# Two-layer transformer trunk with attention, gated feed-forward and top-two expert routing

A Trainium2 kernel in raw Bass, and a series of changes to it. Each change is traced through the code, then its result is given.

The kernel streams weight units of 2048 columns into 14 slots of `raw`. ScalarE copies each unit to a high half in `whi`, VectorE subtracts to get the low half in `wlo`, and TensorE forms each product with a weight unit from three float32r matmuls. There are `N_DENSE` = 63 dense units, then 8 experts of `PER_EXP` = 42 units each, worked in `EC` = 7 chunks of gate, up and down. Each engine has its own program, and semaphores order them: `loaded`, `hi_rdy`, `lo_rdy` and `w_used` carry the weights, and `m_silu`, `m_h`, `m_tr`, `m_hi` and `m_lo` carry an expert's hidden chunk. An expert's gathered rows lie in columns 0 to `P` of `xth` and `xtl`; columns `P` to `TOK` hold the last hidden chunk and the expert's output, which `scatter` reads during the next expert.

## The inputs

The reference program's inputs, by name, type and shape:

~~~text
x: float32 [1, 256, 1024]
e_w_in: float32 [1, 1024, 2312]
e_b_forget: float32 [1, 8]
e_sinks: float32 [1, 8]
e_w_out: float32 [1, 1024, 1024]
e_ln1_g: float32 [1, 1024]
e_ln1_b: float32 [1, 1024]
e_w_gate: float32 [1, 1024, 2816]
e_w_up: float32 [1, 1024, 2816]
e_w_down: float32 [1, 2816, 1024]
e_ln2_g: float32 [1, 1024]
e_ln2_b: float32 [1, 1024]
o_w_in: float32 [1, 1024, 3072]
o_lambda_q1: float32 [1, 64]
o_lambda_k1: float32 [1, 64]
o_lambda_q2: float32 [1, 64]
o_lambda_k2: float32 [1, 64]
o_subln_g: float32 [1, 128]
o_w_out: float32 [1, 1024, 1024]
o_ln1_g: float32 [1, 1024]
o_ln1_b: float32 [1, 1024]
o_w_router: float32 [1, 1024, 8]
o_w_gate: float32 [1, 8, 1024, 3584]
o_w_up: float32 [1, 8, 1024, 3584]
o_w_down: float32 [1, 8, 3584, 1024]
o_ln2_g: float32 [1, 1024]
o_ln2_b: float32 [1, 1024]
~~~

## The kernel

This version passes the check below. Parts that the changes do not touch are left out, as marked.

~~~python
from contextlib import ExitStack
import numpy as np
import concourse.bass as bass
from concourse import mybir
ALU = mybir.AluOpType
ACT = mybir.ActivationFunctionType
AX_X = mybir.AxisListType.X
F32 = mybir.dt.float32
F32R = mybir.dt.float32r
I32 = mybir.dt.int32
P = 128
D = 1024
TOK = 256
TB = TOK // P
KT = D // P
CHUNK = 64
DH = 64
HEADS = 8
A_Q, A_KV, B_W = 512, 128, 512
D_FF = 2816
N_EXP = 8
D_FFE = 3584
ALPHA = 4.0 ** 0.25
EPS = 1e-5
LAMBDA_INIT = 0.8 - 0.6 * float(np.exp(-0.3))
BIG = 3.0e38
UNIT = 2048
FC = D_FF // 256
EC = D_FFE // 512
U_IN_E, U_OUT, U_FFN, U_IN_O = 10, 4, 3 * FC, 12
K_OUT_E = U_IN_E
K_FFN = K_OUT_E + U_OUT
K_IN_O = K_FFN + U_FFN
K_OUT_O = K_IN_O + U_IN_O
N_DENSE = K_OUT_O + U_OUT
PER_EXP = 6 * EC
SPLIT_AHEAD = 3
N_MOE = N_EXP * PER_EXP
N_PASS1 = N_MOE + SPLIT_AHEAD
DENSE_SLOTS = 7
SLOTS = 14
assert N_DENSE % DENSE_SLOTS == 0 and PER_EXP % SLOTS == 0
assert N_DENSE % SPLIT_AHEAD == 0 and PER_EXP % SPLIT_AHEAD == 0
FFN_ORDER = []
# ... lines 45 to 47 left out
EXP_ORDER = []
# ... lines 49 to 53 left out
C_ID, C_TRI, C_QS, C_IOTA, C_REV, C_TOK, C_END = 0, 128, 384, 388, 516, 524, 526
BIAS_W = 384
B_A, B_B, B_C, B_END = 0, 384, 768, 1152
GROUPS = [("A", 0, 0), ("A", 1, 0), ("B", 0, 0), ("B", 1, 0),
          ("C", 0, 0), ("C", 0, 1), ("C", 1, 0), ("C", 1, 1)]
TR_BEFORE = [0]
for _kind, _qblk, _map in GROUPS:
    TR_BEFORE.append(TR_BEFORE[-1] + (2 * (_qblk + 1) if _kind != "C" or _map == 1 else 0))
WARM_START, WARM_FIRST, WARM_NORM, WARM_HEADS = 9, 26, 16, 8
WARM_ROUTE = (12, 16, 10)
def hidden_after(what, c):
    if what == "up" and c in (0, FC - 1):
        return c
    if what == "down" and c + 1 < FC - 1:
        return c + 1
    return None
def slope(h):
    return 2.0 ** (-(h + 1))
def dense_slot(k):
    if k < N_DENSE:
        return k % DENSE_SLOTS, k // DENSE_SLOTS + 1
    return moe_slot(k - N_DENSE)
def moe_slot(m):
    s = (m + DENSE_SLOTS) % SLOTS
    return s, (N_DENSE // DENSE_SLOTS if s < DENSE_SLOTS else 0) + m // SLOTS + 1
LAST_SLOT = moe_slot(N_MOE - SLOTS)[0]
TAIL_BANKS = (7, 4, 0, 2)
def trunk(nc, x_in, w_dense, w_moe, cst, bias_cst, vec_rows, sinks, b_forget, lam_rows, subln, w_router, out):
    with ExitStack() as ctx:
        def sb(name, shape, dt=F32):
            return ctx.enter_context(nc.sbuf_tensor(name, shape, dt))
        def sem(name):
            return ctx.enter_context(nc.semaphore(name))
# ... lines 87 to 119 left out
        x_rows = nc.dram_tensor("x_rows", (TOK, D), F32, kind="Internal").ap()
# ... lines 121 to 127 left out
        fz = extra[:, 5376:5520].rearrange("p (i n) -> p i n", n=16)
        qo = extra[:, 0:2048].rearrange("p (b t) -> p b t", t=TOK)
        ko = extra[:, 2048:4096].rearrange("p (b t) -> p b t", t=TOK)
        vo = extra[:, 4096:6144].rearrange("p (t n) -> p t n", t=TB)
        S = [extra[:, 6144 + 2048 * i:8192 + 2048 * i].rearrange("p (h n) -> p h n", h=8) for i in range(2)]
        spare = biasb[:, :, :].rearrange("p h n -> p (h n)")
        xg = spare[:, 2048:3072]
        PT2 = [extra[:, 10240 + 2048 * i:12288 + 2048 * i].rearrange("p (k n) -> p k n", k=2) for i in range(2)]
        PT = 2 * PT2 + [None, PT2[0], None, PT2[1]]
        def hidden(c):
            if c < FC - 1:
                return hth[:, :], htl[:, :]
            return (t[:, 0:2, :].rearrange("p k n -> p (k n)") for t in (xth, xtl))
        gb_extra = extra[:, 12288:14336].rearrange("p (i n) -> p i n", i=2)
        gb_last = raw[:, LAST_SLOT * UNIT:(LAST_SLOT + 1) * UNIT].rearrange("p (i n) -> p i n", i=2)
        xo = raw[:, (LAST_SLOT + 1) * UNIT:(LAST_SLOT + 2) * UNIT].rearrange("p (t n) -> p t n", t=TB)
        bias = work[:, 0:B_END]
        wr_raw = extra[:, 5712:5776].rearrange("p (k n) -> p k n", n=8)
        sub_g = work[:, B_END:B_END + 128]
        lam_in = extra[:, 5520:5712].rearrange("p (i n) -> p i n", n=DH)
        lam_in2 = biasb[:, 0, 0:DH]
        ohot = work[:, 1024:1280].rearrange("p (t s) -> p t s", t=TB)
        def out_half(t, nn):
            return t[:, 4 - 4 * nn:8 - 4 * nn, P:TOK]
        def expert_hidden(c, f):
            if c < EC - 1:
                return hth[:, f * P:(f + 1) * P], htl[:, f * P:(f + 1) * P]
            return xth[:, f, P:TOK], xtl[:, f, P:TOK]
        def expert_hidden_all(c):
            if c < EC - 1:
                return [t[:, :].rearrange("p (k n) -> p k n", k=4) for t in (hth, htl)]
            return [t[:, 0:4, P:TOK] for t in (xth, xtl)]
        def out_bank(nn):
            return ps[5 + nn][:, :].rearrange("p (k n) -> p k n", k=4)
        rt = [htmp[:, 16 * i:16 * i + 16].rearrange("p (t n) -> p t n", t=TB) for i in range(16)]
        r1 = [htmp[:, 256 + 2 * i:258 + 2 * i] for i in range(8)]
        ident = con[:, C_ID:C_ID + 128]
        tri = con[:, C_TRI:C_TRI + 128]
        ones = con[:, C_TRI + 128:C_TRI + 256]
        iota = con[:, C_IOTA:C_IOTA + 128]
        revidx = con[:, C_REV:C_REV + 8]
        ps = [ctx.enter_context(nc.psum_tensor(f"ps{i}", [P, 512], F32)) for i in range(8)]
        loaded = [sem(f"loaded{i}") for i in range(SLOTS)]
        c_in = sem("consts_in")
        x_here = [sem(f"x_block{tb}_in") for tb in range(TB)]
# ... lines 173 to 245 left out
        OUT_BANKS = [(0,), (1,), (2,), (3,), None, (0, 1), None, (2, 3)]
        def prob_banks(g):
            return (0, 1) if g == 3 else (6, 7)
        def tile_of(t, i):
            if t == 1:
                return i % 2, i // 2, (2, 3, 0, 1)[i]
            return i // 2, i % 2, i
        BETWEEN = [{4: [("scores", 0, 4)], 5: [("turn", 0, 0), ("scores", 1, 0)],
# ... lines 254 to 258 left out
        def heads_in_psum(qblk):
            return [ps[OUT_BANKS[5 + 2 * qblk][h // 4]][:, (h % 4) * P:(h % 4) * P + P] for h in range(8)]
        VALUE_ORDER = (0, 1, 2, 3, 5, 7)
        SCORE_ORDER = (0, 2, 1, 3, 4, 6, 5, 7)
        def score_at(h):
            return ps[2 * (h % 2) + h // 4], (h // 2 % 2) * 256
        def unit(t, j):
            return t[:, j % SPLIT_AHEAD, :]
        def as_cols(t, j):
            return unit(t, j).rearrange("p (k n) -> p k n", k=KT)
        def as_rows(t, j):
            return unit(t, j).rearrange("p (k n) -> p k n", k=2)
        def as_half(t, j):
            return unit(t, j).rearrange("p (k n) -> p k n", k=4)
        def yb(tb, n):
            return ps[4 + 2 * tb + n]
        block = ctx.enter_context(nc.Block())
        @block.sync
        def _(sp):
            def load(src, s):
                sp.dma_start(raw[:, s * UNIT:(s + 1) * UNIT], src).then_inc(loaded[s], 16)
# ... lines 280 to 285 left out
            for m in range(SLOTS):
# ... lines 287 to 292 left out
                else:
                    sp.wait_ge(lo_rdy, N_DENSE + m - 2 * DENSE_SLOTS + 1)
                load(w_moe[m], moe_slot(m)[0])
            with sp.Fori(0, N_EXP - 1) as e:
                for j in range(PER_EXP):
                    sp.wait_ge(lo_rdy, e * PER_EXP + (N_DENSE + j + 1))
                    load(w_moe[e * PER_EXP + (SLOTS + j)], moe_slot(SLOTS + j)[0])
            for m in range(SLOTS + (N_EXP - 1) * PER_EXP, N_MOE):
                sp.wait_ge(lo_rdy, N_DENSE + m - SLOTS + 1)
                load(w_moe[m], moe_slot(m)[0])
            def store(n):
                for tb in range(TB):
                    sp.wait_ge(src_rdy, 9 + 2 * n + tb)
                    sp.dma_start(out[0, tb * P:(tb + 1) * P, :], xo[:, tb, :]).then_inc(stored, 16)
# ... lines 307 to 309 left out
            with sp.If(more > 0):
# ... lines 311 to 313 left out
                with sp.Fori(N_EXP, 2 * N_EXP - 1) as e:
                    for j in range(PER_EXP):
                        sp.wait_ge(lo_rdy, e * PER_EXP + (N_DENSE + j + 1))
                        load(w_moe[(e - N_EXP) * PER_EXP + (SLOTS + j)], moe_slot(SLOTS + j)[0])
                for m in range(SLOTS + (N_EXP - 1) * PER_EXP, N_PASS1):
                    sp.wait_ge(lo_rdy, N_DENSE + N_MOE + m - SLOTS + 1)
                    load(w_moe[m], moe_slot(m)[0])
                store(1)
# ... lines 322 to 325 left out
        def _(pool):
# ... lines 327 to 337 left out
            def gather_rows(n):
                pool.wait_ge(ix_rdy, n)
                pool.wait_ge(ga_ps, n)
                pool.indirect_dma_start(out=xg, out_offset=None, in_=x_rows[:, :],
                                        in_offset=bass.IndirectOffsetOnAxis(ap=slot_tok[:, 0:1], axis=0),
                                        bounds_check=TOK - 1, oob_is_err=False).then_inc(ga_in, 16)
            pool.wait_ge(xr_out, 32)
            for n in range(1, N_EXP):
                gather_rows(n)
            pool.wait_ge(lo_rdy, N_DENSE + N_MOE - SLOTS + 1)
            pool.dma_start(gb_last, vec_rows[3].partition_broadcast(P)).then_inc(gb_in, 16)
            pool.wait_ge(flag_rdy, 1)
            more = pool.value_load(flag[0:1, 0:1], min_val=0, max_val=1)
            with pool.If(more > 0):
                for n in range(N_EXP, 2 * N_EXP + 1):
                    gather_rows(n)
                pool.wait_ge(lo_rdy, N_DENSE + N_MOE + N_PASS1)
                pool.dma_start(gb_last, vec_rows[3].partition_broadcast(P)).then_inc(gb_in, 16)
            with pool.Else():
                pool.nop()
        @block.tensor
        def _(pe):
            mm = pe.matmul
            def three(o, lh, ll, rh, rl, start, stop):
                mm(o, lh, rh, start=start, stop=False)
                mm(o, lh, rl, start=False, stop=False)
                return mm(o, ll, rh, start=False, stop=stop)
            def keep_warm(n, bank, tile=ident):
                for _ in range(n):
                    mm(ps[bank][:, 0:P], tile, tile, start=True, stop=True)
# ... lines 368 to 388 left out
            def to_rows(k, bank):
                h, l = as_cols(whi, k), as_cols(wlo, k)
                for b in range(2):
                    for kt in range(KT):
                        c = slice(b * P, b * P + P)
                        r = three(ps[bank][:, b * TOK:(b + 1) * TOK], h[:, kt, c], l[:, kt, c],
                                  xth[:, kt, :], xtl[:, kt, :], kt == 0, kt == KT - 1)
                return r
            def to_cols(k, bank, n, blocks=range(TB)):
                h, l = as_cols(whi, k), as_cols(wlo, k)
                for tb in blocks:
                    for kt in range(KT):
                        t = slice(tb * P, tb * P + P)
                        r = three(ps[bank][:, tb * 256:tb * 256 + n], xth[:, kt, t], xtl[:, kt, t],
                                  h[:, kt, 0:n], l[:, kt, 0:n], kt == 0, kt == KT - 1)
                return r
            def project(k0, kinds):
                g = 0 if k0 == 0 else 4
                seen = 0 if k0 == 0 else U_IN_E
                for i, width in enumerate(kinds):
# ... lines 409 to 412 left out
                    r = to_cols(k, 4 + i % 2, width) if width else to_rows(k, 4 + i % 2)
                    r.then_inc(w_used, 1)
                    if k == 3:
                        cumulate()
# ... lines 417 to 498 left out
            def mix(k, tb, first, last, lh, ll):
# ... lines 500 to 505 left out
                if tb == 1:
                    r.then_inc(w_used, 1)
                elif last:
                    r.then_inc(sum_rdy, 1)
            def out_rows(k0, u, tb):
                pe.wait_ge(lo_rdy, k0 + u + 1)
                mix(k0 + u, tb, u == 0, u == U_OUT - 1,
                    lambda r2, tb: xth[:, 2 * u + r2, tb * P:(tb + 1) * P],
                    lambda r2, tb: xtl[:, 2 * u + r2, tb * P:(tb + 1) * P])
# ... lines 515 to 541 left out
            def down(c, tb, k):
                h, l = hidden(c)
                mix(k, tb, c == 0, c == FC - 1,
                    lambda r2, tb: h[:, r2 * TOK + tb * P:r2 * TOK + (tb + 1) * P],
                    lambda r2, tb: l[:, r2 * TOK + tb * P:r2 * TOK + (tb + 1) * P])
# ... lines 547 to 553 left out
            for i, (what, c) in enumerate(FFN_ORDER):
# ... lines 555 to 568 left out
                else:
                    if what == "gate" and c >= 2:
                        pe.wait_ge(f_h, c - 1)
                    r = to_rows(k, (0 if what == "gate" else 2) + c % 2)
                    r.then_inc(w_used, 1)
            turn(3)
            project(K_IN_O, 8 * [None] + 4 * [256])
# ... lines 576 to 604 left out
            def find_rows(n):
                pe.wait_ge(oh_rdy, n + 1)
                pe.wait_ge(oht_rdy, n + 1)
                for tb in range(TB):
                    r = mm(ps[7][:, 256:257], ohot[:, tb, :], con[:, C_TOK + tb:C_TOK + tb + 1],
                           start=tb == 0, stop=tb == TB - 1)
                r.then_inc(ix_ps, 1)
            def turn_rows(n):
                pe.wait_ge(ga_in, n * 16)
                for kt in range(KT):
                    bank = ps[1 if kt < 4 else 3]
                    r = pe.transpose(bank[:, (kt % 4) * P:(kt % 4) * P + P], xg[:, kt * P:(kt + 1) * P], ident)
                r.then_inc(ga_ps, 1)
            def scatter(n, tb):
# ... lines 619 to 621 left out
                for nn in range(2):
# ... lines 623 to 627 left out
                    mm(bank[:, :], ohot_t[:, tb * P:(tb + 1) * P], out_half(xtl, nn),
                       start=False, stop=True).then_inc(sc_ps, 1)
            def scatter_last(n, nn):
                if nn == 0:
                    pe.wait_ge(oht_rdy, n + 1)
# ... lines 633 to 646 left out
            def expert(e, last=False):
                def hidden_t(c):
                    pe.wait_ge(m_h, e * EC + (c + 1))
                    if c == 0:
                        pe.wait_ge(sc_acc, e * 4 + 4)
                    for i in range(4):
                        r = pe.transpose(ps[4][:, i * P:(i + 1) * P], htmp[:, i * P:(i + 1) * P], ident)
                    r.then_inc(m_tr, 1)
                def down(c, half, j, r2, n):
                    hh, hl = expert_hidden(c, 2 * half + r2)
                    cc = slice(n * 512, n * 512 + 512)
                    return three(ps[5 + n][:, :], hh, hl, as_rows(whi, j)[:, r2, cc], as_rows(wlo, j)[:, r2, cc],
                                 c == 0 and half == 0 and r2 == 0, c == EC - 1 and half == 1 and r2 == 1)
                for j, (what, c, half) in enumerate(EXP_ORDER):
                    if j == 0:
                        pe.wait_ge(ga_lo, e + 1)
                    pe.wait_ge(lo_rdy, e * PER_EXP + (N_DENSE + j + 1))
                    if what == "down":
                        if half == 0:
                            pe.wait_ge(m_lo, e * EC + (c + 1))
                        if last and c == EC - 1:
                            if half == 1:
                                for n in range(2):
# ... lines 670 to 675 left out
                                    if n == 0:
                                        r.then_inc(y_half, 1)
                                r.then_inc(w_used, 2)
                            continue
                        for r2 in range(2):
                            for n in range(2):
                                r = down(c, half, j, r2, n)
                    else:
                        bank = ps[(0 if what == "gate" else 2) + c % 2]
                        h, l = as_half(whi, j), as_half(wlo, j)
                        for i in range(4):
                            kt = 4 * half + i
                            r = three(bank[:, :], xth[:, kt, 0:P], xtl[:, kt, 0:P], h[:, i, :], l[:, i, :],
                                      kt == 0, kt == KT - 1)
                    r.then_inc(w_used, 1)
                    if j == 1:
                        scatter(e, 0)
# ... lines 693 to 726 left out
        def _(act):
            A = act.activation
            def hi(wait, used, j, slot):
                act.wait_ge(loaded[slot], wait)
                if used is not None:
                    act.wait_ge(w_used, used)
                A(unit(whi, j), raw[:, slot * UNIT:(slot + 1) * UNIT], ACT.Copy).then_inc(hi_rdy, 1)
            def split(k):
                s, n = dense_slot(k)
                hi(16 * n, k - SPLIT_AHEAD + 1 if k >= SPLIT_AHEAD else None, k, s)
            def splits(k):
                if k + 2 not in (K_FFN, K_IN_O, N_DENSE):
                    split(k + SPLIT_AHEAD)
            def turned(t, tiles=range(4)):
                for i in tiles:
                    tb, half, bank = tile_of(t, i)
                    act.wait_ge(xt_ps, 4 * t + i + 1)
                    A(xth[:, 4 * half:4 * half + 4, tb * P:(tb + 1) * P],
                      ps[bank][:, :].rearrange("p (k n) -> p k n", k=4), ACT.Copy).then_inc(xth_rdy, 1)
            chained = [0]
            def link(r):
                chained[0] += 1
                r.then_inc(act_self, 1)
                act.wait_ge(act_self, chained[0])
            def root(i, v, n):
                A(std[:, i, 0:v.shape[1]], v, ACT.Sqrt, bias=eps[:, 0:1], scale=1.0 / n).then_inc(std_rdy, 1)
            def norm_mean(n, tb):
                st = stats[:, tb, :]
                for h in range(2):
                    act.wait_ge(added, 4 * n + 2 * tb + h + 1)
                    r = A(spare[:, h * 512:(h + 1) * 512], acc[:, tb, h * 512:(h + 1) * 512], ACT.Copy,
                          accum_out=st[:, h:h + 1])
                link(r)
                link(A(st[:, 2:3], st[:, 1:2], ACT.Copy, scale=-1.0 / D))
                A(st[:, 3:4], st[:, 0:1], ACT.Identity, bias=st[:, 2:3], scale=-1.0 / D).then_inc(mean_rdy, 1)
            def norm_root(n, tb):
                st = stats[:, tb, :]
                act.wait_ge(mean_rdy, 2 * n + tb + 1)
                link(A(spare[:, 1024:2048], acc[:, tb, :], ACT.Square, bias=st[:, 3:4], accum_out=st[:, 4:5]))
                root(tb, st[:, 4:5], D)
            def norm(k, n, t):
                A(stats[:, 0, 5:6], eps[:, 0:1], ACT.Sqrt)
                norm_mean(n, 0)
                norm_root(n, 0)
                norm_mean(n, 1)
                norm_root(n, 1)
                turned(t)
                split(k - 1 + SPLIT_AHEAD)
            def exps(g):
                act.wait_ge(neg_rdy, g + 1)
                nk = P * (GROUPS[g][1] + 1)
                for h in range(8):
                    A(S[g % 2][:, h, 0:nk], S[g % 2][:, h, 0:nk], ACT.Exp, bias=negm[:, g % 2, h:h + 1],
                      accum_out=sm[:, g % 4, h:h + 1]).then_inc(e_rdy, 1)
                if GROUPS[g][0] == "A":
                    A(den[:, g % 2, :], den[:, g % 2, :], ACT.Exp).then_inc(snk_exp, 1)
# ... lines 783 to 792 left out
            def between(layer, i):
                for what, g, _ in BETWEEN[layer].get(i, ()):
                    if what == "scores":
                        exps(g)
                    if what == "turn":
                        probs_out(g)
            def even_end():
                turned(1, (0, 1))
                exps(3)
                split(U_IN_E - 1 + SPLIT_AHEAD)
                probs_out(3)
                turned(1, (2, 3))
            def evac_even(i):
                b = ps[4 + i % 2][:, :].rearrange("p (b t) -> p b t", b=2)
                act.wait_ge(w_used, i + 1)
                if i == 0:
                    A(ve[:, :, 0:A_KV], b[:, :, 0:A_KV], ACT.Copy)
# ... lines 810 to 823 left out
            def evac_odd(i):
                b = ps[4 + i % 2][:, :].rearrange("p (b t) -> p b t", b=2)
                act.wait_ge(w_used, K_IN_O + i + 1)
                if i >= 8:
                    r = A(vo[:, :, (i - 8) * 256:(i - 7) * 256], b, ACT.Copy)
# ... lines 829 to 844 left out
            for k in range(N_DENSE):
# ... lines 846 to 851 left out
                if K_FFN <= k < K_IN_O:
                    what, c = FFN_ORDER[k - K_FFN]
                    if what == "up":
                        act.wait_ge(w_used, k + 1)
                        if c:
                            act.wait_ge(f_lo, c)
                        A(htmp[:, :], ps[c % 2][:, :], ACT.Silu).then_inc(f_silu, 1)
                    n = hidden_after(what, c)
                    if n is not None:
                        act.wait_ge(w_used, k + 1)
                        act.wait_ge(f_h, n + 1)
                        A(list(hidden(n))[0], htmp[:, :], ACT.Copy).then_inc(f_hi, 1)
                if k == K_IN_O - 1:
                    norm(k, 1, 3)
# ... lines 866 to 885 left out
                if k == K_OUT_O - 1:
                    A(stats[:, 0, 5:6], eps[:, 0:1], ACT.Sqrt)
                    for tb in range(TB):
                        act.wait_ge(o_ps, VALUE_ORDER.index(5 + 2 * tb) + 1)
                        for h, o in enumerate(heads_in_psum(tb)):
                            r = A(spare[:, (8 * tb + h) * P:(8 * tb + h + 1) * P], o, ACT.Square,
                                  accum_out=var[:, tb, h:h + 1])
                        r.then_inc(sq_rdy, 1)
                        act.wait_ge(var_rdy, tb + 1)
                        root(tb, var[:, tb, :], P)
                        turned(4, (2 * tb, 2 * tb + 1))
            act.wait_ge(top_v, 1)
            A(r1[3], r1[2], ACT.Exp).then_inc(top_s, 1)
            act.wait_ge(flag_rdy, 1)
            A(xth[:, :, P:TOK], iota.unsqueeze(1).to_broadcast([P, 8, P]), ACT.Copy, scale=0.0).then_inc(ye_rdy, 1)
            A(ohot_t[:, :], con[:, 0:256], ACT.Copy, scale=0.0).then_inc(oht_rdy, 1)
            def gathered(n):
                for q in range(2):
                    act.wait_ge(ga_ps, n + 1)
                    r = A(xth[:, 4 * q:4 * q + 4, 0:P], ps[1 + 2 * q][:, :].rearrange("p (k n) -> p k n", k=4), ACT.Copy)
                r.then_inc(ga_hi, 1)
            def hidden_hi(e, c):
                act.wait_ge(m_tr, e * EC + (c + 1))
                A(expert_hidden_all(c)[0], ps[4][:, :].rearrange("p (k n) -> p k n", k=4), ACT.Copy).then_inc(m_hi, 1)
            def expert(e, last=False):
                for j, (what, c, half) in enumerate(EXP_ORDER):
                    s, n = moe_slot(j + SPLIT_AHEAD)
                    if j == PER_EXP - 4:
                        hidden_hi(e, EC - 1)
                    if j == PER_EXP - 1:
                        if last:
                            act.wait_ge(y_half, 1)
                            A(out_half(xth, 0), out_bank(0), ACT.Copy).then_inc(ye_rdy, 1)
                        act.wait_ge(w_used, e * PER_EXP + (N_DENSE + j + 1))
                        for nn in range(1 if last else 0, 2):
                            A(out_half(xth, nn), out_bank(nn), ACT.Copy).then_inc(ye_rdy, 1)
                    if j < PER_EXP - 3 or not last:
                        hi(e * (16 * (PER_EXP // SLOTS)) + 16 * n, e * PER_EXP + (N_DENSE + j + 1), j, s)
                    if j == 6:
                        act.wait_ge(oht_ps, e + 1)
                        A(ohot_t[:, :], ps[7][:, 0:256], ACT.Copy).then_inc(oht_rdy, 1)
                    if (what, half) == ("up", 1):
                        act.wait_ge(w_used, e * PER_EXP + (N_DENSE + j + 1))
                        A(htmp[:, :], ps[c % 2][:, :], ACT.Silu).then_inc(m_silu, 1)
                    if (what, half) == ("gate", 1) and c:
                        hidden_hi(e, c - 1)
                    if j == PER_EXP - 3 and not last:
                        gathered(e + 1)
                    if j == PER_EXP - 3 and last:
                        A(stats[:, 1, 5:6], eps[:, 0:1], ACT.Sqrt)
            gathered(0)
            A(r1[3], r1[3], ACT.Silu)
            with act.Fori(0, N_EXP - 1) as e:
                expert(e)
            expert(N_EXP - 1, True)
            for tb in range(TB):
                norm_root(3, tb)
            more = act.value_load(flag[0:1, 0:1], min_val=0, max_val=1)
            with act.If(more > 0):
                for j in range(SPLIT_AHEAD):
                    s, n = moe_slot(N_MOE + j)
                    hi(16 * n, N_DENSE + N_MOE + j - SPLIT_AHEAD + 1, j, s)
                A(r1[3], r1[3], ACT.Silu)
                gathered(N_EXP)
                with act.Fori(N_EXP, 2 * N_EXP) as e:
                    expert(e)
                A(stats[:, 1, 5:6], eps[:, 0:1], ACT.Sqrt)
                for tb in range(TB):
                    norm_root(4, tb)
# ... lines 955 to 957 left out
        def _(dve):
            chained = [0]
            def link(r):
                chained[0] += 1
                r.then_inc(dve_self, 1)
                dve.wait_ge(dve_self, chained[0])
            def lo(count, j, slot):
                dve.wait_ge(hi_rdy, count)
                dve.tensor_tensor(unit(wlo, j), raw[:, slot * UNIT:(slot + 1) * UNIT],
                                  unit(whi, j).bitcast(F32), ALU.subtract).then_inc(lo_rdy, 1)
            def split(k):
                lo(k + 1, k, dense_slot(k)[0])
            def splits(k):
                if k + 2 not in (K_FFN, K_IN_O, N_DENSE):
                    split(k + SPLIT_AHEAD)
            def turned(t, tiles=range(4)):
                for i in tiles:
                    tb, half, bank = tile_of(t, i)
                    part = (slice(None), slice(4 * half, 4 * half + 4), slice(tb * P, (tb + 1) * P))
                    dve.wait_ge(xth_rdy, 4 * t + i + 1)
                    dve.tensor_tensor(xtl[part], ps[bank][:, :].rearrange("p (k n) -> p k n", k=4),
                                      xth[part].bitcast(F32), ALU.subtract).then_inc(xtl_rdy, 1)
            def score_max(g):
# ... lines 981 to 985 left out
                for i, h in enumerate(SCORE_ORDER):
                    dve.wait_ge(s_ps, 4 * g + i // 2 + 1)
                    bank, c0 = score_at(h)
                    dve.tensor_tensor_reduce(
# ... lines 990 to 993 left out
                        op0=ALU.subtract if kind == "B" else ALU.add, op1=ALU.max,
                        accum_out=mx[:, g % 2, h:h + 1]).then_inc(s_max, 1)
                dve.wait_ge(s_max, 8 * g + 8)
                if kind == "A":
                    link(dve.scalar_tensor_tensor(out=negm[:, g % 2, :], in0=mx[:, g % 2, :], scalar=-1.0,
                                                  in1=snk[:, 1, :], op0=ALU.mult, op1=ALU.min))
                    dve.tensor_tensor(den[:, g % 2, :], snk[:, 0, :], negm[:, g % 2, :], ALU.add).then_inc(neg_rdy, 1)
                else:
                    dve.tensor_scalar(negm[:, g % 2, :], mx[:, g % 2, :], -1.0, None, ALU.mult).then_inc(neg_rdy, 1)
# ... lines 1003 to 1015 left out
            def combine(g):
# ... lines 1017 to 1023 left out
                for h in range(8):
                    dve.scalar_tensor_tensor(out=S[0][:, h, 0:nk], in0=S[1][:, h, 0:nk], scalar=ratio[:, h:h + 1],
                                             in1=S[0][:, h, 0:nk], op0=ALU.mult, op1=ALU.add).then_inc(combined, 1)
                link(dve.reciprocal(rec[:, qblk, :], sm[:, g % 4 - 1, :]))
                dve.tensor_tensor(den[:, qblk, :], rec[:, qblk, :], rec[:, qblk, :], ALU.mult)
            def head_norm(qblk):
                dve.wait_ge(sq_rdy, qblk + 1)
                dve.tensor_tensor(var[:, qblk, :], var[:, qblk, :], den[:, qblk, :], ALU.mult).then_inc(var_rdy, 1)
            def head_norm_end(qblk):
                dve.wait_ge(std_rdy, 5 + qblk)
                link(dve.reciprocal(std[:, qblk, :], std[:, qblk, :]))
                link(dve.tensor_tensor(std[:, qblk, :], std[:, qblk, :], rec[:, qblk, :], ALU.mult))
                for h, o in enumerate(heads_in_psum(qblk)):
                    r = dve.scalar_tensor_tensor(out=acc[:, qblk, h * P:(h + 1) * P], in0=o,
                                                 scalar=std[:, qblk, h:h + 1], in1=sub_g,
                                                 op0=ALU.mult, op1=ALU.mult)
                r.then_inc(src_rdy, 1)
            def between(layer, i):
                for what, g, _ in BETWEEN[layer].get(i, ()):
                    if what == "scores":
                        score_max(g)
                    if what == "values" and layer == 0:
                        head_out(g)
            def even_end():
                score_max(3)
                turned(1, (0, 1))
                head_out(2)
                split(U_IN_E - 1 + SPLIT_AHEAD)
                head_out(3)
                turned(1, (2, 3))
            def odd_end():
                head_norm(0)
                head_norm_end(0)
                turned(4, (0, 1))
                split(K_OUT_O - 1 + SPLIT_AHEAD)
                head_norm(1)
                head_norm_end(1)
                turned(4, (2, 3))
            def norm_sum(k, n, tb):
                if tb == 0:
                    dve.wait_ge(sum_rdy, n + 1)
                else:
                    dve.wait_ge(w_used, k + 1)
                for h in range(2):
                    c = slice(h * 512, h * 512 + 512)
                    dve.scalar_tensor_tensor(out=acc[:, tb, c], in0=x[:, tb, c], scalar=ALPHA,
                                             in1=yb(tb, h)[:, :], op0=ALU.mult, op1=ALU.add).then_inc(added, 1)
            def norm_end(n, tb, roots, gb):
                if tb == 0:
                    dve.wait_ge(gb_in, 16 * (n + 1))
                dve.wait_ge(mean_rdy, 2 * n + tb + 1)
                link(dve.scalar_tensor_tensor(out=x[:, tb, :], in0=acc[:, tb, :], scalar=stats[:, tb, 3:4],
                                              in1=gb[:, 0, :], op0=ALU.add, op1=ALU.mult))
                dve.wait_ge(std_rdy, roots + tb + 1)
                link(dve.reciprocal(std[:, tb, 0:1], std[:, tb, 0:1]))
                dve.scalar_tensor_tensor(out=x[:, tb, :], in0=x[:, tb, :], scalar=std[:, tb, 0:1],
                                         in1=gb[:, 1, :], op0=ALU.mult, op1=ALU.add).then_inc(src_rdy, 1)
            def norm(k, n, roots, t):
                norm_sum(k, n, 0)
                norm_end(n, 0, roots, gb_extra)
                norm_sum(k, n, 1)
                norm_end(n, 1, roots, gb_extra)
                turned(t)
                split(k - 1 + SPLIT_AHEAD)
            dve.memset(htmp[:, 0:P], 0.0).then_inc(zeroed, 1)
            link(dve.memset(eps[:, :], EPS))
            dve.wait_ge(c_in, 16)
            turned(0)
            split(0)
            split(1)
            split(2)
            for k in range(N_DENSE):
                if k < U_IN_E:
                    between(0, k)
                if K_IN_O <= k < K_OUT_O:
                    between(1, k - K_IN_O)
                if k == K_FFN - 1:
                    norm(k, 0, 0, 2)
                if K_FFN <= k < K_IN_O:
                    what, c = FFN_ORDER[k - K_FFN]
                    if what == "up":
                        dve.wait_ge(f_silu, c + 1)
                        dve.tensor_tensor(htmp[:, :], htmp[:, :], ps[2 + c % 2][:, :], ALU.mult).then_inc(f_h, 1)
                    n = hidden_after(what, c)
                    if n is not None:
                        h, l = hidden(n)
                        dve.wait_ge(f_hi, n + 1)
                        dve.tensor_tensor(l, htmp[:, :], h.bitcast(F32), ALU.subtract).then_inc(f_lo, 1)
                if k == K_IN_O - 1:
                    norm(k, 1, 2, 3)
# ... lines 1114 to 1117 left out
                if k == 1:
# ... lines 1119 to 1122 left out
                    dve.tensor_tensor_reduce(out=htmp[:, DH:2 * DH], in0=lam_in[:, 2, :], in1=lam_in2, scale=1.0,
                                             scalar=0.0, op0=ALU.mult, op1=ALU.add, accum_out=lam[:, 1:2]).then_inc(lam_v, 1)
                    dve.wait_ge(lam_s, 1)
                    link(dve.tensor_tensor(lam[:, 2:3], lam[:, 1:2], lam[:, 0:1], ALU.subtract))
# ... lines 1127 to 1134 left out
                    dve.wait_ge(fg_s, 1)
                    dve.tensor_scalar(fz[:, 3, :], fz[:, 2, :], 1.0, None, ALU.add).then_inc(fg_v, 1)
                    dve.wait_ge(fg_v, 2)
                    link(dve.tensor_scalar(fz[:, 5, :], fz[:, 3, :], -1.0, None, ALU.add))
# ... lines 1139 to 1173 left out
            def over(a):
                return a.unsqueeze(2).to_broadcast([P, TB, 8])
            def pick_top(src, m, k1, oh):
                link(dve.tensor_reduce(m, src, AX_X, ALU.max))
                link(dve.tensor_tensor(eq, src, over(m), ALU.is_equal))
                link(dve.tensor_tensor(cand, eq, rev_b, ALU.mult))
                link(dve.tensor_reduce(k1, cand, AX_X, ALU.max))
                link(dve.tensor_tensor(oh, cand, over(k1), ALU.is_equal))
            dve.wait_ge(lg_ps, 1)
            dve.tensor_copy(lgt[:, :], ps[0][0:8, 0:TOK]).then_inc(lgt_rdy, 1)
            dve.wait_ge(lg_ps, 2)
            link(dve.tensor_copy(lg, ps[2][:, 0:16].rearrange("p (t n) -> p t n", t=TB)))
# ... lines 1186 to 1188 left out
            link(dve.tensor_tensor(r1[2], r1[1], r1[0], ALU.subtract))
            dve.tensor_tensor(chosen, oh1, oh2, ALU.add).then_inc(sel_rdy, 1)
            link(dve.memset(gates[:, :, 0:1], 0.0))
            dve.memset(posm[:, :, 16:17], -1.0).then_inc(top_v, 1)
# ... lines 1193 to 1208 left out
            def expert_out_lo(n, last):
                for nn in range(2):
                    dve.wait_ge(ye_rdy, 2 * n + (nn + 2))
                    r = dve.tensor_tensor(out_half(xtl, nn), out_bank(nn), out_half(xth, nn).bitcast(F32), ALU.subtract)
                    if nn == 1:
                        r.then_inc(yl_rdy, 1)
                    elif last:
                        r.then_inc(y_first, 1)
                        scattered_last(N_EXP, 0)
            def one_hot(n, e):
                for tb in range(TB):
                    r = dve.tensor_scalar(ohot[:, tb, :], iota, posm[:, tb, bass.ds(e, 1)], None, ALU.is_equal)
                r.then_inc(oh_rdy, 1)
            def gathered(n):
                dve.wait_ge(ga_hi, n + 1)
                for q in range(2):
                    part = (slice(None), slice(4 * q, 4 * q + 4), slice(0, P))
                    r = dve.tensor_tensor(xtl[part], ps[1 + 2 * q][:, :].rearrange("p (k n) -> p k n", k=4),
                                          xth[part].bitcast(F32), ALU.subtract)
                r.then_inc(ga_lo, 1)
            def scattered(n, tb):
                for nn in range(2):
                    i = 2 * tb + nn
                    o = acc[:, tb, nn * 512:(nn + 1) * 512]
                    dve.wait_ge(sc_ps, n * 4 + (i + 1))
                    dve.scalar_tensor_tensor(out=o, in0=ps[7 if i % 2 == 0 else 4][:, :],
                                             scalar=gates[:, tb, bass.ds(n, 1)], in1=o,
                                             op0=ALU.mult, op1=ALU.add).then_inc(sc_acc, 1)
            def scattered_last(n, nn):
                for tb in range(TB):
                    o = acc[:, tb, nn * 512:(nn + 1) * 512]
                    dve.wait_ge(tail_ps, 4 * (n // N_EXP - 1) + 2 * nn + tb + 1)
                    dve.scalar_tensor_tensor(out=o, in0=ps[TAIL_BANKS[2 * nn + tb]][:, :],
                                             scalar=gates[:, tb, n:n + 1], in1=o, op0=ALU.mult, op1=ALU.add,
                                             accum_out=stats[:, tb, nn:nn + 1]).then_inc(tail_acc, 1)
            def hidden_lo(e, c):
                dve.wait_ge(m_hi, e * EC + (c + 1))
                h, l = expert_hidden_all(c)
                dve.tensor_tensor(l, ps[4][:, :].rearrange("p (k n) -> p k n", k=4), h.bitcast(F32),
                                  ALU.subtract).then_inc(m_lo, 1)
            def expert(e, last=False):
                for j, (what, c, half) in enumerate(EXP_ORDER):
                    if j == 1:
                        scattered(e, 0)
                    if j == 3:
                        scattered(e, 1)
                    if j == PER_EXP - 4:
                        hidden_lo(e, EC - 1)
                    if j == PER_EXP - 1:
                        expert_out_lo(e, last)
                    if j < PER_EXP - 3 or not last:
                        lo(e * PER_EXP + (N_DENSE + j + SPLIT_AHEAD + 1), j, moe_slot(j + SPLIT_AHEAD)[0])
                    if (what, half) == ("up", 1):
                        dve.wait_ge(m_silu, e * EC + (c + 1))
                        dve.tensor_tensor(htmp[:, :], htmp[:, :], ps[2 + c % 2][:, :], ALU.mult).then_inc(m_h, 1)
                    if j == 6 and not last:
                        dve.wait_ge(oht_ps, e + 1)
                        one_hot(e + 1, e + 1)
                    if j == 9 and not last:
                        dve.wait_ge(ix_ps, e + 1)
                        dve.tensor_copy(slot_tok[:, :], ps[7][:, 256:257]).then_inc(ix_rdy, 1)
                    if (what, half) == ("gate", 1) and c:
                        hidden_lo(e, c - 1)
                    if j == PER_EXP - 3 and not last:
                        gathered(e + 1)
            one_hot(0, 0)
            dve.wait_ge(ye_rdy, 1)
            dve.tensor_scalar(xtl[:, :, P:TOK], iota.unsqueeze(1).to_broadcast([P, 8, P]), 0.0, None,
                              ALU.mult).then_inc(yl_rdy, 1)
            gathered(0)
            def last_norm(n):
                dve.wait_ge(gb_in, 16 * (n + 1))
                for tb in range(TB):
                    dve.wait_ge(tail_acc, 4 * (n - 2) - 1 + tb)
                    dve.tensor_scalar(stats[:, tb, 3:4], stats[:, tb, 0:1], stats[:, tb, 1:2], -1.0 / D,
                                      ALU.add, ALU.mult).then_inc(mean_rdy, 1)
                for tb in range(TB):
                    dve.wait_ge(mean_rdy, 2 * n + tb + 1)
                    r = dve.scalar_tensor_tensor(out=xo[:, tb, :], in0=acc[:, tb, :], scalar=stats[:, tb, 3:4],
                                                 in1=gb_last[:, 0, :], op0=ALU.add, op1=ALU.mult)
                link(r)
                for tb in range(TB):
                    dve.wait_ge(std_rdy, 2 * n + 2 + tb + 1)
                    link(dve.reciprocal(std[:, tb, 0:1], std[:, tb, 0:1]))
                    dve.scalar_tensor_tensor(out=xo[:, tb, :], in0=xo[:, tb, :], scalar=std[:, tb, 0:1],
                                             in1=gb_last[:, 1, :], op0=ALU.mult, op1=ALU.add).then_inc(src_rdy, 1)
            with dve.Fori(0, N_EXP - 1) as e:
                expert(e)
# ... lines 1297 to 1337 left out
def col_units(w):
    n = w.shape[1] // 256
    return w.reshape(KT, P, n, 256).transpose(2, 1, 0, 3).reshape(n, P, UNIT)
def row_units(w):
    n = w.shape[0] // 256
    return w.reshape(n, 2, P, D).transpose(0, 2, 1, 3).reshape(n, P, UNIT)
# ... lines 1344 to 1369 left out
def kernel(**inputs):
# ... lines 1371 to 1391 left out
    args = [nc.dram_tensor(k, v.shape, mybir.dt.from_np(v.dtype), kind="ExternalInput").ap()
            for k, v in arrays.items()]
    out = nc.dram_tensor("out", (1, TOK, D), F32, kind="ExternalOutput").ap()
# ... lines 1395 to 1398 left out
~~~

## The check

Each version is built for the chip and then run in the instruction-level simulator with its race detector on. The run must end, and the outputs must be finite and agree with the reference within bounds. A version can fail by a data race (a PSUM bank conflict among them), a semaphore race, a deadlock, NaN or inf, wrong values, a read of memory that it has not written, or a refusal by the build. The simulator fills memory that was never written with NaN and refuses most reads of bytes that still belong to an earlier tile.

## Change 1, to the kernel above

This one passes the check and is taken as given; some later changes start from it.

~~~diff
--- before.py
+++ after.py
@@ -1241,6 +1241,9 @@
                     dve.scalar_tensor_tensor(out=o, in0=ps[TAIL_BANKS[2 * nn + tb]][:, :],
                                              scalar=gates[:, tb, n:n + 1], in1=o, op0=ALU.mult, op1=ALU.add,
                                              accum_out=stats[:, tb, nn:nn + 1]).then_inc(tail_acc, 1)
+            def gated(e, c):
+                dve.wait_ge(m_silu, e * EC + (c + 1))
+                dve.tensor_tensor(htmp[:, :], htmp[:, :], ps[2 + c % 2][:, :], ALU.mult).then_inc(m_h, 1)
             def hidden_lo(e, c):
                 dve.wait_ge(m_hi, e * EC + (c + 1))
                 h, l = expert_hidden_all(c)
~~~

## Change 2, on top of change 1

~~~diff
--- before.py
+++ after.py
@@ -904,12 +904,17 @@
                     act.wait_ge(ga_ps, n + 1)
                     r = A(xth[:, 4 * q:4 * q + 4, 0:P], ps[1 + 2 * q][:, :].rearrange("p (k n) -> p k n", k=4), ACT.Copy)
                 r.then_inc(ga_hi, 1)
+            def gated(e, j, c):
+                act.wait_ge(w_used, e * PER_EXP + (N_DENSE + j + 1))
+                A(htmp[:, :], ps[c % 2][:, :], ACT.Silu).then_inc(m_silu, 1)
             def hidden_hi(e, c):
                 act.wait_ge(m_tr, e * EC + (c + 1))
                 A(expert_hidden_all(c)[0], ps[4][:, :].rearrange("p (k n) -> p k n", k=4), ACT.Copy).then_inc(m_hi, 1)
             def expert(e, last=False):
                 for j, (what, c, half) in enumerate(EXP_ORDER):
                     s, n = moe_slot(j + SPLIT_AHEAD)
+                    if (what, half, c) == ("up", 1, EC - 1):
+                        gated(e, j, c)
                     if j == PER_EXP - 4:
                         hidden_hi(e, EC - 1)
                     if j == PER_EXP - 1:
@@ -924,9 +929,8 @@
                     if j == 6:
                         act.wait_ge(oht_ps, e + 1)
                         A(ohot_t[:, :], ps[7][:, 0:256], ACT.Copy).then_inc(oht_rdy, 1)
-                    if (what, half) == ("up", 1):
-                        act.wait_ge(w_used, e * PER_EXP + (N_DENSE + j + 1))
-                        A(htmp[:, :], ps[c % 2][:, :], ACT.Silu).then_inc(m_silu, 1)
+                    if (what, half) == ("up", 1) and c < EC - 1:
+                        gated(e, j, c)
                     if (what, half) == ("gate", 1) and c:
                         hidden_hi(e, c - 1)
                     if j == PER_EXP - 3 and not last:
@@ -1059,6 +1063,9 @@
                 head_norm(1)
                 head_norm_end(1)
                 turned(4, (2, 3))
+            def negated_mean(tb):
+                dve.tensor_scalar(stats[:, tb, 3:4], stats[:, tb, 0:1], stats[:, tb, 1:2], -1.0 / D,
+                                  ALU.add, ALU.mult).then_inc(mean_rdy, 1)
             def norm_sum(k, n, tb):
                 if tb == 0:
                     dve.wait_ge(sum_rdy, n + 1)
@@ -1067,7 +1074,10 @@
                 for h in range(2):
                     c = slice(h * 512, h * 512 + 512)
                     dve.scalar_tensor_tensor(out=acc[:, tb, c], in0=x[:, tb, c], scalar=ALPHA,
-                                             in1=yb(tb, h)[:, :], op0=ALU.mult, op1=ALU.add).then_inc(added, 1)
+                                             in1=yb(tb, h)[:, :], op0=ALU.mult, op1=ALU.add,
+                                             accum_out=stats[:, tb, h:h + 1]).then_inc(added, 1)
+                dve.wait_ge(added, 4 * n + 2 * tb + 2)
+                negated_mean(tb)
             def norm_end(n, tb, roots, gb):
                 if tb == 0:
                     dve.wait_ge(gb_in, 16 * (n + 1))
@@ -1084,7 +1094,8 @@
                 norm_sum(k, n, 1)
                 norm_end(n, 1, roots, gb_extra)
                 turned(t)
-                split(k - 1 + SPLIT_AHEAD)
+                if k < N_DENSE - 1:
+                    split(k - 1 + SPLIT_AHEAD)
             dve.memset(htmp[:, 0:P], 0.0).then_inc(zeroed, 1)
             link(dve.memset(eps[:, :], EPS))
             dve.wait_ge(c_in, 16)
@@ -1255,15 +1266,16 @@
                         scattered(e, 0)
                     if j == 3:
                         scattered(e, 1)
+                    if (what, half, c) == ("up", 1, EC - 1):
+                        gated(e, c)
                     if j == PER_EXP - 4:
                         hidden_lo(e, EC - 1)
                     if j == PER_EXP - 1:
                         expert_out_lo(e, last)
                     if j < PER_EXP - 3 or not last:
                         lo(e * PER_EXP + (N_DENSE + j + SPLIT_AHEAD + 1), j, moe_slot(j + SPLIT_AHEAD)[0])
-                    if (what, half) == ("up", 1):
-                        dve.wait_ge(m_silu, e * EC + (c + 1))
-                        dve.tensor_tensor(htmp[:, :], htmp[:, :], ps[2 + c % 2][:, :], ALU.mult).then_inc(m_h, 1)
+                    if (what, half) == ("up", 1) and c < EC - 1:
+                        gated(e, c)
                     if j == 6 and not last:
                         dve.wait_ge(oht_ps, e + 1)
                         one_hot(e + 1, e + 1)
~~~

The change runs the last chunk's `gated` before the weight split on both engines, adds sums and `negated_mean` to VectorE's `norm_sum`, and makes VectorE's `norm` skip `split` at `k == N_DENSE - 1`. Two things are to be checked: whether `stats` and `mean_rdy` have one ordered producer per norm, and whether every `wlo` unit counted by `lo_rdy` is still produced.

ScalarE's `norm_mean` still waits for `added` at `4 * n + 2 * tb + h + 1`, writes `accum_out=st[:, h:h + 1]`, then column 3 with one `mean_rdy`. VectorE's `norm_sum` now writes the same two sums, raises `added` twice, and waits for `4 * n + 2 * tb + 2`. `negated_mean` then reads columns 0 and 1, writes column 3 and raises `mean_rdy` again.

For tb = 0 ScalarE may start writing column 0 at 4n + 1, and VectorE reads it at 4n + 2. Both counts come from VectorE's own instructions, and no ScalarE semaphore stands between. The read of `stats` is unordered against ScalarE's write. `mean_rdy` also rises four times per norm, where waits at `2 * n + tb + 1` allow for two.

`splits` passes over `k + 2` equal to `N_DENSE`: k = 61, unit 64. The guarded `split(k - 1 + SPLIT_AHEAD)` at k = 62 names unit 64 as well, while ScalarE's `norm` keeps its `split`. Where `norm` is called at k = 62, in lines left out, VectorE loses that low half and one `lo_rdy` increment. This second fault belongs to k = 62; VectorE's first norm, at k = 13, already meets the race on `stats`.

Verdict: it fails with a data race.

Result: the version failed with a data race.

~~~text
RaceCondition: Single-core race (core 0)
READ(stats) without proper synchronization with prior op WRITE(stats) which is Activation instruction #90, but this READ is only synchronized with Activation instructions through #88.
Prior Instruction I-6953 : ACT Activation wait:S[norm_input_ready]>=1 out=[dt.float32@biasb_set:[[3072, 128], [1, 512]], dt.float32@stats_set:[[12, 128], [1, 1]]] in=[dt.float32@acc_set:[[2048, 128], [1, 512]], 0, 1, 0] func=ActivationFunctionType.Copy 
[cut]
~~~

## Change 3, on top of change 1

~~~diff
--- before.py
+++ after.py
@@ -904,12 +904,17 @@
                     act.wait_ge(ga_ps, n + 1)
                     r = A(xth[:, 4 * q:4 * q + 4, 0:P], ps[1 + 2 * q][:, :].rearrange("p (k n) -> p k n", k=4), ACT.Copy)
                 r.then_inc(ga_hi, 1)
+            def gated(e, j, c):
+                act.wait_ge(w_used, e * PER_EXP + (N_DENSE + j + 1))
+                A(htmp[:, :], ps[c % 2][:, :], ACT.Silu).then_inc(m_silu, 1)
             def hidden_hi(e, c):
                 act.wait_ge(m_tr, e * EC + (c + 1))
                 A(expert_hidden_all(c)[0], ps[4][:, :].rearrange("p (k n) -> p k n", k=4), ACT.Copy).then_inc(m_hi, 1)
             def expert(e, last=False):
                 for j, (what, c, half) in enumerate(EXP_ORDER):
                     s, n = moe_slot(j + SPLIT_AHEAD)
+                    if (what, half, c) == ("up", 1, EC - 1):
+                        gated(e, j, c)
                     if j == PER_EXP - 4:
                         hidden_hi(e, EC - 1)
                     if j == PER_EXP - 1:
@@ -1255,15 +1260,16 @@
                         scattered(e, 0)
                     if j == 3:
                         scattered(e, 1)
+                    if (what, half, c) == ("up", 1, EC - 1):
+                        gated(e, c)
                     if j == PER_EXP - 4:
                         hidden_lo(e, EC - 1)
                     if j == PER_EXP - 1:
                         expert_out_lo(e, last)
                     if j < PER_EXP - 3 or not last:
                         lo(e * PER_EXP + (N_DENSE + j + SPLIT_AHEAD + 1), j, moe_slot(j + SPLIT_AHEAD)[0])
-                    if (what, half) == ("up", 1):
-                        dve.wait_ge(m_silu, e * EC + (c + 1))
-                        dve.tensor_tensor(htmp[:, :], htmp[:, :], ps[2 + c % 2][:, :], ALU.mult).then_inc(m_h, 1)
+                    if (what, half) == ("up", 1) and c < EC - 1:
+                        gated(e, c)
                     if j == 6 and not last:
                         dve.wait_ge(oht_ps, e + 1)
                         one_hot(e + 1, e + 1)
~~~

The change adds a ScalarE `gated` call before `hi` for chunk `EC - 1`, keeps ScalarE's inline Silu for every chunk, and moves VectorE's multiply for that chunk ahead of `lo`. Two things are to be checked: whether VectorE's wait on `m_silu` ahead of `lo` can always be met, and whether `htmp` receives one Silu and `m_silu` one increment per chunk.

Let j be the step of ("up", 1) with c = 6. ScalarE's `gated` waits for `w_used` at `e * PER_EXP + (N_DENSE + j + 1)`, TensorE's use of unit j, which needs `lo_rdy` at that same count. VectorE's `lo` in step i serves unit i + 3, so step j - 3 supplied it. ScalarE raises `m_silu` to 7 in the first expert without step j's `lo`, and VectorE's wait ahead of `lo` can be met.

ScalarE's inline test remains `if (what, half) == ("up", 1):`, with no bound on c. At c = 6 it also holds in step j, after `hi`. Two Silus therefore write all of `htmp` from `ps[0]`, both waiting for one `w_used` count, which the second finds already reached.

The `hi` between them waits on `loaded` and `w_used`, and neither tells that the first Silu has finished. Between chunks `hidden_hi(e, c - 1)` waits on `m_tr`; here no such wait exists. The second write of `htmp` is unordered against the first, and against VectorE's multiply that the first `m_silu` releases. The eighth `m_silu` per expert distorts only later waits.

Verdict: it fails with a data race.

Result: the version failed with a data race.

~~~text
RaceCondition: Single-core race (core 0)
WRITE(htmp) without proper synchronization with prior op WRITE(htmp) which is Activation instruction #346, but this WRITE is only synchronized with Activation instructions through #342.
Prior Instruction I-7638 : ACT Activation wait:S[w_used]>=R[Activation_tmp_7635] out=[dt.float32@htmp_set:[[512, 128], [1, 512]]] in=[dt.float32@ps0_set:[[512, 128], [1, 512]], 0, 1, 0] func=ActivationFunctionType.Silu  update:S[expert_silu]++1
Current Instruction I-7643 : ACT Activation wait:S[w_used]>=R[Activation_tmp_7635] out=[dt.float32@htmp_set:[[512, 128], [1, 512]]] in=[dt.float32@ps0_set:[[512, 128], [1, 512]], 0, 1, 0] func=ActivationFunctionType.Silu  update:S[expert_silu]++1
~~~

## Change 4, on top of change 1

~~~diff
--- before.py
+++ after.py
@@ -1255,15 +1255,16 @@
                         scattered(e, 0)
                     if j == 3:
                         scattered(e, 1)
+                    if (what, half, c) == ("up", 1, EC - 1):
+                        gated(e, c)
                     if j == PER_EXP - 4:
                         hidden_lo(e, EC - 1)
                     if j == PER_EXP - 1:
                         expert_out_lo(e, last)
                     if j < PER_EXP - 3 or not last:
                         lo(e * PER_EXP + (N_DENSE + j + SPLIT_AHEAD + 1), j, moe_slot(j + SPLIT_AHEAD)[0])
-                    if (what, half) == ("up", 1):
-                        dve.wait_ge(m_silu, e * EC + (c + 1))
-                        dve.tensor_tensor(htmp[:, :], htmp[:, :], ps[2 + c % 2][:, :], ALU.mult).then_inc(m_h, 1)
+                    if (what, half) == ("up", 1) and c < EC - 1:
+                        gated(e, c)
                     if j == 6 and not last:
                         dve.wait_ge(oht_ps, e + 1)
                         one_hot(e + 1, e + 1)
~~~

The change makes VectorE run the last chunk's multiply through `gated` before that step's `lo`, leaving the other chunks after `lo` and ScalarE's order as it was. Two things are to be checked: whether ScalarE can reach the Silu that raises `m_silu` without the `lo_rdy` increment now behind it, and whether each chunk is multiplied into `htmp` exactly once before `hidden_lo` needs it.

Let j be the step of ("up", 1) with c = 6. ScalarE's `hi` there waits on `loaded[slot]` and on `w_used` at `e * PER_EXP + (N_DENSE + j + 1)`; the Silu waits for the same `w_used` count. TensorE takes unit j at that count of `lo_rdy`, supplied in VectorE's step j - 3, because `lo` in step i serves unit i + 3. The load of unit j + 3 needs `lo_rdy` only for the unit 14 places before it.

Step j's `lo` waits on `hi_rdy`, and that `hi` waits on `w_used` for unit j, so TensorE never needed this `lo` to finish unit j. The order `hi`, Silu, multiply, `lo` closes no circle.

`c < EC - 1` sends chunks 0 to 5 to the later call, and the equality sends chunk 6 to the earlier one. That makes seven multiplies and seven `m_h` per expert, each behind its `m_silu`. `lo` does not touch `htmp`. `hidden_lo(e, EC - 1)` waits on `m_hi`, behind `m_tr` and `hidden_t`'s wait for `m_h` at 7e + 7, so the transposes read the finished product.

Verdict: it passes the check.

Result: the version passed the check.

## Change 5, on top of change 4

~~~diff
--- before.py
+++ after.py
@@ -904,12 +904,17 @@
                     act.wait_ge(ga_ps, n + 1)
                     r = A(xth[:, 4 * q:4 * q + 4, 0:P], ps[1 + 2 * q][:, :].rearrange("p (k n) -> p k n", k=4), ACT.Copy)
                 r.then_inc(ga_hi, 1)
+            def gated(e, j, c):
+                act.wait_ge(w_used, e * PER_EXP + (N_DENSE + j + 1))
+                A(htmp[:, :], ps[c % 2][:, :], ACT.Silu).then_inc(m_silu, 1)
             def hidden_hi(e, c):
                 act.wait_ge(m_tr, e * EC + (c + 1))
                 A(expert_hidden_all(c)[0], ps[4][:, :].rearrange("p (k n) -> p k n", k=4), ACT.Copy).then_inc(m_hi, 1)
             def expert(e, last=False):
                 for j, (what, c, half) in enumerate(EXP_ORDER):
                     s, n = moe_slot(j + SPLIT_AHEAD)
+                    if (what, half, c) == ("up", 1, EC - 1):
+                        gated(e, j, c)
                     if j == PER_EXP - 4:
                         hidden_hi(e, EC - 1)
                     if j == PER_EXP - 1:
@@ -924,9 +929,8 @@
                     if j == 6:
                         act.wait_ge(oht_ps, e + 1)
                         A(ohot_t[:, :], ps[7][:, 0:256], ACT.Copy).then_inc(oht_rdy, 1)
-                    if (what, half) == ("up", 1):
-                        act.wait_ge(w_used, e * PER_EXP + (N_DENSE + j + 1))
-                        A(htmp[:, :], ps[c % 2][:, :], ACT.Silu).then_inc(m_silu, 1)
+                    if (what, half) == ("up", 1) and c < EC - 1:
+                        gated(e, j, c)
                     if (what, half) == ("gate", 1) and c:
                         hidden_hi(e, c - 1)
                     if j == PER_EXP - 3 and not last:
@@ -1263,8 +1267,9 @@
                         expert_out_lo(e, last)
                     if j < PER_EXP - 3 or not last:
                         lo(e * PER_EXP + (N_DENSE + j + SPLIT_AHEAD + 1), j, moe_slot(j + SPLIT_AHEAD)[0])
-                    if (what, half) == ("up", 1) and c < EC - 1:
-                        gated(e, c)
+                    if (what, half) == ("up", 1):
+                        dve.wait_ge(m_silu, e * EC + (c + 1))
+                        dve.tensor_tensor(htmp[:, :], htmp[:, :], ps[2 + c % 2][:, :], ALU.mult).then_inc(m_h, 1)
                     if j == 6 and not last:
                         dve.wait_ge(oht_ps, e + 1)
                         one_hot(e + 1, e + 1)
~~~

The change moves ScalarE's Silu for chunk `EC - 1` into `gated` ahead of `hi`, and restores VectorE's inline multiply for every chunk while keeping its earlier `gated` call. Two things are to be checked: whether `htmp` is multiplied once and `m_h` raised once per chunk, and whether ScalarE's wait on `w_used` in `gated` is met without the unit that the following `hi` supplies.

At c = 6 VectorE calls `gated(e, c)` before `lo`, and after `lo` the restored `if (what, half) == ("up", 1):` holds too. Both wait for `m_silu` at `e * EC + (c + 1)`, 7 in the first expert, so the second wait is already met. Each reads `htmp`, multiplies by `ps[2]`, writes `htmp` and raises `m_h`.

Between them `lo` waits on `hi_rdy`, and ScalarE's `hi` does not wait on `m_h`. No semaphore orders the second read of `htmp` after the first write. The Trainium skill ("VectorE: DVE Perf Modes") reports that one intervening Vector op removed such staleness, and `lo` intervenes. A chip is still exposed: `htmp` takes the up factor twice, and the first `m_h` lets `hidden_t` read `htmp` before, during or after the second multiply.

ScalarE's `gated` waits for `w_used` of unit j, whose `hi` ran in step j - 3; step j's `hi` supplies unit j + 3. That wait is met, so both multiplies are reached and collide on `htmp`. The eighth `m_h` per expert distorts only later waits.

Verdict: it fails with a data race.

Result: the version failed with a data race.

~~~text
RaceCondition: Single-core race (core 0)
READ(htmp) without proper synchronization with prior op WRITE(htmp) which is DVE instruction #470, but this READ is only synchronized with DVE instructions through #466.
Prior Instruction I-9079 : DVE TensorTensor wait:S[expert_silu]>=R[DVE_tmp_9076] out=[dt.float32@htmp_set:[[512, 128], [1, 512]]] in=[dt.float32@htmp_set:[[512, 128], [1, 512]], dt.float32@ps2_set:[[512, 128], [1, 512]]] op=AluOpType.mult  update:S[expert_hidden]++1
Current Instruction I-9085 : DVE TensorTensor wait:S[expert_silu]>=R[DVE_tmp_9076] out=[dt.float32@htmp_set:[[512, 128], [1, 512]]] in=[dt.float32@htmp_set:[[512, 128], [1, 512]], dt.float32@ps2_set:[[512, 128], [1, 512]]] op=AluOpType.mult  update:S[expert_hidden]++1
~~~
